# A change to a kernel

A Trainium2 kernel in raw Bass. Each change is traced through the code before it is run; then its result is given, and at the end why.

## The inputs

From the reference program:

~~~python
D_MODEL = 1024
BATCH = 1
SEQ = 1024
DEPTH = 1
CHUNK = 64
N_META = 16
SSD_PAD = (-N_META) % CHUNK
D_MIX = 2 * D_MODEL
D_A = D_MIX // 4
D_B = D_MIX // 2
D_C = D_MIX // 4
CONV_A_K = 3
SSM_HEAD_DIM = 64
SSM_HEADS = D_B // SSM_HEAD_DIM
SSM_GROUPS = 2
SSM_HPG = SSM_HEADS // SSM_GROUPS
SSM_STATE = 128
SSM_CONV_K = 4
CONF_K = 31
NORM_EPS = 1e-6
LN_EPS = 1e-5
IN_SIZES = [D_A, D_A, D_A, D_A,
            D_B, D_B, SSM_GROUPS * SSM_STATE, SSM_GROUPS * SSM_STATE, SSM_HEADS,
            D_C, D_C, D_C]
N_IN = int(sum(IN_SIZES))
IN_SPLITS = [int(v) for v in np.cumsum(IN_SIZES)[:-1]]
kernel_name = "hybrid_conv_ssd_conformer_trunk"
_drawn_inputs = setup_inputs
def setup_inputs(seed: int = 0) -> dict:
    key = jax.random.key(seed)
    ks = jax.random.split(key, 20)
    f32 = jnp.float32
    x = jax.random.normal(ks[0], (BATCH, SEQ, D_MODEL), f32)
    meta = jax.random.normal(ks[1], (N_META, D_MODEL), f32)
    pre_g = 1.0 + 0.05 * jax.random.normal(ks[2], (DEPTH, D_MODEL), f32)
    post_g = 1.0 + 0.05 * jax.random.normal(ks[3], (DEPTH, D_MODEL), f32)
    w_in = jax.random.normal(ks[4], (DEPTH, D_MODEL, N_IN), f32) * D_MODEL ** -0.5
    w_out = jax.random.normal(ks[5], (DEPTH, D_MIX, D_MODEL), f32) * D_MIX ** -0.5
    conv_a_w = jax.random.normal(ks[6], (DEPTH, CONV_A_K, D_A), f32) * CONV_A_K ** -0.5
    n_xbc = D_B + 2 * SSM_GROUPS * SSM_STATE
    ssm_conv_w = jax.random.normal(ks[7], (DEPTH, SSM_CONV_K, n_xbc), f32) * SSM_CONV_K ** -0.5
    ssm_conv_b = 0.02 * jax.random.normal(ks[8], (DEPTH, n_xbc), f32)
    dt0 = jnp.exp(jax.random.uniform(ks[9], (DEPTH, SSM_HEADS), f32, math.log(1e-3), math.log(1e-1)))
    dt_bias = dt0 + jnp.log(-jnp.expm1(-dt0))
    a_log = jnp.log(jax.random.uniform(ks[10], (DEPTH, SSM_HEADS), f32, 1.0, 16.0))
    d_skip = 1.0 + 0.1 * jax.random.normal(ks[11], (DEPTH, SSM_HEADS), f32)
    ssm_norm_g = 1.0 + 0.05 * jax.random.normal(ks[12], (DEPTH, D_B), f32)
    conf_conv_w = jax.random.normal(ks[13], (DEPTH, CONF_K, D_C), f32) * CONF_K ** -0.5
    conf_conv_b = 0.02 * jax.random.normal(ks[14], (DEPTH, D_C), f32)
    conf_ln_g = 1.0 + 0.05 * jax.random.normal(ks[15], (DEPTH, D_C), f32)
    conf_ln_b = 0.02 * jax.random.normal(ks[16], (DEPTH, D_C), f32)
    return {"x": x, "meta": meta, "pre_g": pre_g, "post_g": post_g, "w_in": w_in, "w_out": w_out,
            "conv_a_w": conv_a_w, "ssm_conv_w": ssm_conv_w, "ssm_conv_b": ssm_conv_b,
            "dt_bias": dt_bias, "a_log": a_log, "d_skip": d_skip, "ssm_norm_g": ssm_norm_g,
            "conf_conv_w": conf_conv_w, "conf_conv_b": conf_conv_b,
            "conf_ln_g": conf_ln_g, "conf_ln_b": conf_ln_b}
def setup_inputs(seed=0):
    import zlib
    import numpy as np
    out = dict(_drawn_inputs(seed))
    spreads = {}
    factors = {'ssm_conv_b': 3.322,
     'conf_conv_b': 8.0,
     'conf_ln_g': 5.828,
     'conf_ln_b': 27.045,
     'ssm_norm_g': 3.367}
    for name, (base, spread) in spreads.items():
        noise = np.random.default_rng([zlib.crc32(name.encode()), seed]).standard_normal(out[name].shape)
        drawn = base * np.exp(spread * noise) if base else spread * noise
        out[name] = __import__('jax').numpy.asarray(drawn.astype(out[name].dtype))
    for name, factor in factors.items():
        out[name] = (out[name] * factor).astype(out[name].dtype)
    return out
~~~

## The kernel

This version passes the check below. Parts that the changes do not touch are left out, as marked.

~~~python
from contextlib import ExitStack
import concourse.bass as bass
from concourse import mybir
ALU = mybir.AluOpType
ACT = mybir.ActivationFunctionType
F32 = mybir.dt.float32
F32R = mybir.dt.float32r
P = 128
D = 1024
META = 16
SEQ = 1024
L = META + SEQ
KD = D // P
TOK = SEQ // P
D_A = D_C = 512
D_B = 1024
N_A, N_B, N_C = D_A // P, D_B // P, D_C // P
N_Y = N_A + N_B + N_C
HEADS, HD = 16, 64
GROUPS = 2
HPG = HEADS // GROUPS
GT = N_B // GROUPS
KA, KS, KC = 3, 4, 31
HALF = 512
NORM_EPS, LN_EPS = 1e-6, 1e-5
FULL = [(0, 348), (348, 346), (694, 346)]
REAL = [(META, HALF), (META + HALF, HALF)]
CREDIT = 1
class Phase:
    def __init__(self, before, rounds, slots, chunks, banks=None):
        self.rounds, self.slots, self.chunks = rounds, slots, chunks
        self.tile0 = before.tile0 + before.rounds * len(before.slots) if before else 0
        self.chunk0 = before.chunk0 + before.rounds * before.per_round if before else 0
# ... lines 34 to 36 left out
    def tile(self, i, p):
        return self.tile0 + i * len(self.slots) + p
    def chunk(self, i, q):
        return self.chunk0 + i * self.per_round + q
    def first(self, p):
        return sum(map(len, self.chunks[:p]))
# ... lines 43 to 45 left out
PH_FIRST = Phase(None, 1, [0, 1, 2], [FULL] * 3)
PH_XC = Phase(PH_FIRST, 3, [0, 1, 2, 0, 1], [FULL] * 5)
PH_X3 = Phase(PH_XC, 1, [0, 1, 2], [FULL] * 3)
PH_AS = Phase(PH_X3, 4, [0, 1, 0, 1], [FULL, FULL, REAL, REAL], [0, 1, 2, 0, 1, 2, 0, 1, 2, 3])
# ... lines 50 to 52 left out
BY_TOKEN = (6, 7)
# ... lines 54 to 56 left out
PRM = {}
# ... lines 58 to 60 left out
    PRM[_name] = (sum(n for _, n in PRM.values()), _n)
N_PRM = sum(n for _, n in PRM.values())
def hybrid_mixer_kernel(nc, xT, x, w_tiles, params, post_g, acum_dram, out):
    ctx = ExitStack()
    BASE = 288
    def at(name, offset, shape, dtype=F32):
        return nc.alloc_sbuf_tensor_at(name, shape, dtype, offset=4 * (BASE + offset))
    h_hi = at("h_hi", 0, [P, KD, L], F32R)
# ... lines 69 to 76 stand in the diff
    lo_a = at("lo_a", YA, [P, N_A, SEQ], F32R)
    lo_b = at("lo_b", XBC, [P, N_B, L], F32R)
    lo_c = at("lo_c", YC, [P, N_C, SEQ], F32R)
# ... lines 80 to 82 left out
    w_raw = at("w_raw", o, [P, 3, 1024])
    w_lo = at("w_lo", o, [P, 3, 1024], F32R)
    w_hi = at("w_hi", o + 3072, [P, 3, 1024], F32R)
# ... lines 86 to 92 stand in the diff
                        ("credits", [P, 16])]:
        n = 1
        for s in shape[1:]:
# ... lines 96 to 98 left out
    ones_d, ones_c, ones, tri, ident, mask4 = (small[n] for n in ("ones_d", "ones_c", "ones", "tri", "ident", "mask4"))
    prm, cur_ssm, cur_conf, cur_a = (small[n] for n in ("prm", "cur_ssm", "cur_conf", "cur_a"))
    dts, cur_dt, a_neg, dt_dec, r_b, ssq, ssq0, r_out, r_in, r_c, credits = (
        small[n] for n in ("dts", "cur_dt", "a_neg", "dt_dec", "r_b", "ssq", "ssq0", "r_out", "r_in", "r_c", "credits"))
    W = o
    x_in = at("x_in", KD * L, [P, KD, L])
# ... lines 105 to 121 stand in the diff
    ea = at("ea", W + 4096, [P, N_B, P])
    xd = [at("xd0", W + 5120, [P, HPG, HD]), at("xd1", W + 8368, [P, HPG, HD])]
    xdd = [at("xdd0", W + 5632, [P, HPG, HD]), at("xdd1", W + 8880, [P, HPG, HD])]
# ... lines 125 to 127 left out
    ytmp = at("ytmp", W + 9392, [P, GT, P])
# ... lines 129 to 131 left out
    sqs = at("sqs", W + 3072, [P, SEQ])
    csq = at("csq", W + 4096, [P, N_C, SEQ])
    diag_c = at("diag_c", W + 8192, [P, TOK, P])
# ... lines 135 to 144 stand in the diff
        return ctx.enter_context(nc.semaphore(name))
    prm_in, w_in = sem("prm_in"), [sem(f"w_in{s}") for s in range(3)]
    xch_in = [sem(f"xch_in{n}") for n in range(3)]
    consts = sem("consts")
    sq_done, stat_done, sd_done, diag_done, rbc_done, hn_done, hhi_done, h_ready = map(
        sem, ("sq_done", "stat_done", "sd_done", "diag_done", "rbc_done", "hn_done", "hhi_done", "h_ready"))
    whi_done, wlo_done = sem("whi_done"), sem("wlo_done")
    in_done, in_evac = sem("in_done"), sem("in_evac")
    dve_step = sem("dve_step")
    dtT_done, dt_abs, dt_act, sp_abs, dt_den, dt_ready = map(
# ... lines 155 to 161 stand in the diff
    turn_done, bcb_done, xd_done, m_done, scan_done, y_done, st_done = map(
        sem, ("turn_done", "bcb_done", "xd_done", "m_done", "scan_done", "y_done", "st_done"))
    au_done, aconv_done, ab_done, ya_done = map(sem, ("au_done", "aconv_done", "ab_done", "ya_done"))
    cmean_done, cmid_done, csq_done, cvar_done, csd_done, cdiag_done, crbc_done, cnorm_done, csilu_done, yc_done = map(
        sem, ("cmean_done", "cmid_done", "csq_done", "cvar_done", "csd_done", "cdiag_done", "crbc_done",
              "cnorm_done", "csilu_done", "yc_done"))
    zb_done, sqs_done, bms_done, bsd_done, rb_done = map(sem, ("zb_done", "sqs_done", "bms_done", "bsd_done", "rb_done"))
    yhi_done, ylo_done, out_done, pass_done, part_done, sum_done = map(
        sem, ("yhi_done", "ylo_done", "out_done", "pass_done", "part_done", "sum_done"))
    ssq_done, ssq0_done, osd_done, x_tm_in, pg_in, scaled_done, fin_done, saved = (
        sem("ssq_done"), sem("ssq0_done"), sem("osd_done"), [sem("x_tm_in0"), sem("x_tm_in1")], sem("pg_in"),
# ... lines 173 to 191 left out
    def _(eng):
        def load_w(slot, tile):
            src = w_tiles[tile] if isinstance(tile, int) else w_tiles[bass.ds(tile, 1)].rearrange("o p n -> p (o n)")
# ... lines 195 to 200 left out
        def next_w(ph, i, p):
            eng.wait_ge(in_done, ph.chunk(i, ph.first(p)))
            last = p + 1 == len(ph.slots)
# ... lines 204 to 212 left out
        eng.dma_start(acum_dram, acum_rows[:]).then_inc(rows_saved, 16)
        eng.wait_ge(rows_saved, 16)
        eng.wait_ge(scan_done, CREDIT)
        def load_decays(m):
            for g in range(GROUPS):
# ... lines 218 to 223 stand in the diff
                eng.dma_start(ea[HD * h:HD * (h + 1)], src.partition_broadcast(HD)).then_inc(ea_in, 16)
        with eng.Fori(0, PH_AS.rounds) as j:
            load_decays(j * 2)
# ... lines 227 to 275 left out
        eng.affine_select(out=ident[:], in_=ident[:], compare_op=ALU.not_equal, fill=1.0, base=0,
                          pattern=[[-1, P]], channel_multiplier=1).then_inc(consts, 1)
        eng.affine_select(out=tri[:], in_=tri[:], compare_op=ALU.is_ge, fill=0.0, base=0,
                          pattern=[[1, P]], channel_multiplier=-1).then_inc(consts, 1)
        eng.affine_select(out=mask4[:, 2:4, :], in_=mask4[:, 2:4, :], compare_op=ALU.is_ge, fill=0.0, base=0,
                          pattern=[[0, 2], [1, P]], channel_multiplier=-1).then_inc(consts, 1)
    @block.scalar
    def _(eng):
# ... lines 284 to 287 left out
        def split_next(ph, i, p):
            if p + 1 < len(ph.slots):
                split_w(ph.slots[p + 1], ph.loads(i, p + 1))
            else:
                split_w(0, ph.loads0[0] + (i + 1) * ph.slots.count(0) + 1)
        def evac(ph, i, q, dst, func=ACT.Copy, rows=P, bias=0.0):
            p = next(p for p in range(len(ph.slots) - 1, -1, -1) if q >= ph.first(p))
            a, w = ph.chunks[p][q - ph.first(p)]
            eng.wait_ge(in_done, ph.chunk(i, q) + 1)
            act(dst, ps[0:rows, ph.banks[q], 0:w], func, bias=bias).then_inc(in_evac, 1)
# ... lines 298 to 303 left out
        def rms(n):
            eng.wait_ge(stat_done, n + 1)
            act(r_in[:, 3 * n:3 * n + 3], ps[:, bO, 3 * n:3 * n + 3], ACT.Sqrt, bias=prm_col("norm_eps")).then_inc(sd_done, 1)
        def head_in(n):
            a, w = FULL[n]
            eng.wait_ge(hn_done, n + 1)
            act(h_hi[:, :, a:a + w], x_in[:, :, a:a + w], ACT.Copy).then_inc(hhi_done, 1)
        def first_out(n):
            a, w = FULL[n]
# ... lines 313 to 319 stand in the diff
        split_w(0, 1)
        rms(0)
        squares(1)
# ... lines 323 to 333 left out
        split_w(0, 2)
        eng.wait_ge(dt_abs, 1)
        act(sp[1][:], sp[0][:], ACT.Abs).then_inc(sp_abs, 1)
# ... lines 337 to 386 stand in the diff
                    act(e[g][:], e[g][:], ACT.Exp).then_inc(exp_done, 1)
            def exp_off(m):
# ... lines 389 to 395 stand in the diff
                a, w = FULL[q]
                lo, s = max(a, META - PAD_A), META - PAD_A
                eng.wait_ge(in_done, ph.chunk(j, q) + 1)
                act(t1[:, lo - s:a + w - s], ps[:, ph.banks[q], lo - a:w], ACT.Copy).then_inc(in_evac, 1)
                if q == 1:
                    exps(m)
            exp_off(m)
            split_next(ph, j, 1)
            eng.wait_ge(ab_done, CREDIT + j)
# ... lines 405 to 412 stand in the diff
                a, w = REAL[q]
                evac(ph, j, 6 + q, t2[:, a:a + w])
                if q == 0:
# ... lines 416 to 499 left out
    def _(eng):
        mm = eng.matmul
# ... lines 502 to 509 left out
        def chunk(ph, i, p, q, bank, a, w):
            if q == ph.first(p):
                eng.wait_ge(wlo_done, ph.tile(i, p) + 1)
            eng.wait_ge(in_evac, ph.chunk(i, q) - 2)
            products(ph.slots[p], bank, a, w)
        def tile(ph, i, p, between=()):
            for n, (a, w) in enumerate(ph.chunks[p]):
                q = ph.first(p) + n
                chunk(ph, i, p, q, ph.banks[q], a, w)
                if n < len(between) and between[n]:
                    between[n]()
# ... lines 521 to 528 left out
        def spread(n):
            eng.wait_ge(diag_done, n + 1)
            for c, a in enumerate(stat_tokens(0, FULL[n][1])):
                last = mm(ps[:, 4 + n, a:a + P], ones[:], diag_in[:, c, :], start=True, stop=True)
            last.then_inc(rbc_done, 1)
        def first(n, p):
            eng.wait_ge(h_ready, n + 1)
            if n == 0:
                eng.wait_ge(wlo_done, p + 1)
            else:
                eng.wait_ge(in_evac, 3 * n + p - 2)
            products(p, p, *FULL[n])
# ... lines 541 to 552 left out
        eng.wait_ge(in_evac, 8)
        eng.transpose(ps[0:META, bO, 0:HEADS], dt_cm[:, 0:META], ident[0:HEADS, 0:HEADS])
        for m in range(TOK):
            last = eng.transpose(ps[:, bO, HEADS * (m + 1):HEADS * (m + 2)], dt_cm[:, META + m * P:META + (m + 1) * P],
                                 ident[0:HEADS, 0:HEADS])
        last.then_inc(dtT_done, 1)
# ... lines 559 to 597 stand in the diff
                last.then_inc(turn_done, 1)
            def scan(m, g):
                eng.wait_ge(m_done, m * GROUPS + g + 1)
                eng.wait_ge(y_done, CREDIT + m * GROUPS + g)
# ... lines 602 to 604 left out
                if g == 0:
                    eng.wait_ge(bcb_done, m + 1)
                eng.wait_ge(st_done, m * GROUPS + g + 1)
                for t in range(GT):
                    mm(ps[:, bO, P * t:P * (t + 1)],
                       state[:, HPG * g + 2 * t:HPG * g + 2 * t + 2, :].rearrange("p h d -> p (h d)"),
                       bc_st[:, 2 + g, :], start=True, stop=True)
# ... lines 612 to 622 stand in the diff
            for n in range(N_C):
                last = mm(ps[:, bX + h, :], ones_c[:], y_c[:, n, HALF * h:HALF * (h + 1)], start=(n == 0), stop=(n == N_C - 1))
        last.then_inc(cmean_done, 1)
        tile(PH_Z0, 0, 0)
        tile(PH_Z0, 0, 1)
        eng.wait_ge(csq_done, N_C)
        for t in range(TOK):
            for n in range(N_C):
                last = mm(ps[:, bX, t:t + 1], csq[:, n, P * t:P * (t + 1)], ones_c[:, 0:1], start=(n == 0), stop=(n == N_C - 1))
        last.then_inc(cvar_done, 1)
        tile(PH_Z0, 0, 2)
        eng.wait_ge(cdiag_done, 1)
        for h in range(2):
            last = mm(ps[:, bY + h, :], ones[:], diag_c[:, 4 * h:4 * h + 4, :].rearrange("p t l -> p (t l)"), start=True, stop=True)
# ... lines 637 to 641 left out
        for t in range(TOK):
            last = mm(ps[:, bX, t:t + 1], sqs[:, P * t:P * (t + 1)], ones_d[:, 0:1], start=True, stop=True)
# ... lines 644 to 646 left out
        with eng.Fori(0, 2) as h:
# ... lines 648 to 654 left out
            for n in range(BY_TOKEN[0]):
                eng.wait_ge(wlo_done, PH_OUT.tile(h, n) + 1)
                for kk in range(2):
                    opens, closes = (n, kk) in ((0, 0), (4, 0)), (n, kk) == (3, 1)
                    eng.wait_ge(ylo_done, 2 * n + kk + 1)
                    for t in range(TOK):
# ... lines 661 to 667 left out
                        last = out_products(n, kk, t, opens, closes)
# ... lines 669 to 674 left out
            for t in range(TOK):
                for n in BY_TOKEN:
                    for kk in range(2):
                        last = out_products(n, kk, t, closes=(n, kk) == (BY_TOKEN[1], 1))
                last.then_inc(pass_done, 1)
    @block.vector
    def _(eng):
        class Steps:
            def __init__(self):
                self.done, self.i, self.per, self.n = 0, None, 0, 0
            def enter(self, i, per):
                self.done, self.i, self.per, self.n = self.done + self.n, i, per, 0
# ... lines 687 to 707 stand in the diff
            eng.wait_ge(sd_done, n + 1)
            step(eng.reciprocal(r, r))
# ... lines 710 to 712 left out
            eng.tensor_tensor(diag_in[:], ident[:].unsqueeze(1).broadcast_to([P, 3, P]),
                              r.unsqueeze(2).broadcast_to([P, 3, P]), ALU.mult).then_inc(diag_done, 1)
        def normal(n):
            a, w = FULL[n]
            eng.wait_ge(rbc_done, n + 1)
            for k in range(KD):
                last = eng.scalar_tensor_tensor(x_in[:, k, a:a + w], x_in[:, k, a:a + w], prm_col("pre_g", k), ps[:, 4 + n, 0:w],
# ... lines 720 to 735 left out
        rest_w(2, 2)
        rest_in(1)
# ... lines 738 to 753 stand in the diff
        eng.tensor_copy(sp[0][:, HEADS:NDT], ps[:, bO, HEADS:NDT]).then_inc(dt_abs, 1)
        eng.wait_ge(dt_abs, 1)
# ... lines 756 to 774 left out
        step(eng.scalar_tensor_tensor(dt_all, sp[3][:], 2.0, sp[5][:], ALU.mult, ALU.add))
        after()
# ... lines 777 to 838 stand in the diff
        step(eng.tensor_copy(flat[3], ps[:, bX, 256:256 + NDT]))
# ... lines 840 to 863 stand in the diff
            m = j * 2
            def segs(m, g):
                eng.wait_ge(e_in[g], m * 16 + 16)
                for h in range(HPG):
                    ins = eng.tensor_scalar(e[g][:, h, :], e[g][:, h, :], cur_dt[:, 1, HPG * g + h:HPG * g + h + 1], 0.0,
                                            ALU.subtract, ALU.min)
# ... lines 870 to 878 stand in the diff
                eng.wait_ge(xd_done, CREDIT + m * GROUPS + g + 1)
                step(eng.tensor_tensor(xdd[g][:], xd[g][:], cur_dt[:, 2, hs].unsqueeze(2).broadcast_to([P, HPG, HD]), ALU.mult))
                eng.wait_ge(exp_done, m * GROUPS + g + 1)
                eng.wait_ge(bcb_done, m + 1)
                eng.tensor_tensor(e[g][:], e[g][:], b_cb[:, 2 + g, :].unsqueeze(1).broadcast_to([P, HPG, P]), ALU.mult).then_inc(m_done, 1)
            def current(m):
                eng.wait_ge(st_done, m * GROUPS + 1)
                step(eng.tensor_copy(cur_dt[:], dts[:, :, bass.ds(m + 1, 1), :].rearrange("p a o h -> p a (o h)")))
                after()
            def finish(m, g):
                eng.wait_ge(scan_done, CREDIT + m * GROUPS + g + 1)
# ... lines 890 to 895 left out
                step(eng.tensor_tensor(ytmp[:], ytmp[:], ps[:, bY, :].rearrange("p (t l) -> p t l", t=GT), ALU.add))
                eng.tensor_tensor(st, st, ps[:, bS, :].rearrange("p (h d) -> p h d", d=HD), ALU.add).then_inc(st_done, 1)
# ... lines 898 to 912 stand in the diff
            current(m + 1)
            segs(m + 1, 0)
            segs(m + 1, 1)
            rest_next(ph, j, 2)
            step(eng.tensor_copy(cur_a[:, 0:KA], prm[:, bass.ds(j * KA + PRM["conv_a"][0], KA)]))
            eng.wait_ge(in_evac, ph.chunk(j, 6))
            s = META - PAD_A
# ... lines 920 to 925 stand in the diff
            step(eng.tensor_scalar(ya, t1[:, 0:SEQ], cur_a[:, 0:1], None, ALU.mult))
            after()
            step(eng.scalar_tensor_tensor(ya, t1[:, 1:1 + SEQ], cur_a[:, 1:2], ya, ALU.mult, ALU.add))
            after()
            eng.scalar_tensor_tensor(ya, t1[:, 2:2 + SEQ], cur_a[:, 2:3], ya, ALU.mult, ALU.add).then_inc(aconv_done, 1)
            rest_next(ph, j, 3)
# ... lines 932 to 937 stand in the diff
            eng.wait_ge(ab_done, CREDIT + j + 1)
            eng.tensor_tensor(ya, ya, t1[:, 0:SEQ], ALU.mult).then_inc(ya_done, 1)
        steps.leave(PH_AS.rounds)
        eng.wait_ge(cmean_done, 1)
        for n in range(N_C):
            eng.tensor_tensor(y_c[:, n, :], y_c[:, n, :], banks(bX, 2), ALU.subtract).then_inc(cmid_done, 1)
# ... lines 944 to 1055 left out
        at, n = PRM[name]
# ... lines 1057 to 1063 left out
    at = PRM["gain"][0] + N_A
# ... lines 1065 to 1080 left out
~~~

## The check

Each version is built for the chip and then run in the instruction-level simulator with its race detector on. The run must end, and the outputs must be finite and agree with the reference within bounds. A version can fail by a data race, a semaphore race, a deadlock, NaN or inf, wrong values, a read of memory that it has not written, or a refusal by the build. The simulator fills memory that was never written with NaN and refuses most reads of bytes that still belong to an earlier tile.

## Change 1, to the kernel above

~~~diff
--- before.py
+++ after.py
@@ -69,8 +69,14 @@
     h_lo = at("h_lo", KD * L, [P, KD, L], F32R)
     y_hi = at("y_hi", 0, [P, N_Y, SEQ], F32R)
     o = 2 * KD * L
-    YA, XBC = o, o + N_A * SEQ
+    PAD_C = KC - 1 - META
+    U_STRIDE = (PAD_C + L + 7) // 8 * 8
+    U_BEFORE = 3 * U_STRIDE - 3 * SEQ
+    U = o
+    YA = U + U_BEFORE
+    XBC = U + 4 * U_STRIDE
     YC = XBC + 12 * L
+    u4 = at("u4", U, [P, 4 * U_STRIDE])
     y_a = at("y_a", YA, [P, N_A, SEQ])
     xbc = at("xbc", XBC, [P, 12, L])
     y_c = at("y_c", YC, [P, N_C, SEQ])
@@ -86,7 +92,7 @@
     o += 6144
     small = {}
     for name, shape in [("ones_d", [P, P]), ("ones_c", [P, P]), ("ones", [P, P]), ("tri", [P, P]), ("ident", [P, P]),
-                        ("mask4", [P, 4, P]), ("prm", [P, N_PRM]), ("cur_ssm", [P, 8]), ("cur_conf", [P, KC + 1]),
+                        ("mask4", [P, 4, P]), ("prm", [P, N_PRM]), ("cur_ssm", [P, 3 * (KS + 1)]), ("cur_conf", [P, KC + 1]),
                         ("cur_a", [P, 4]), ("dts", [P, 4, TOK + 1, HEADS]), ("cur_dt", [P, 4, HEADS]),
                         ("a_neg", [P, HEADS]), ("dt_dec", [P, HEADS]), ("r_b", [P, TOK]), ("ssq", [P, 2 * TOK]),
                         ("ssq0", [P, TOK]), ("r_out", [P, TOK]), ("r_in", [P, 9]), ("r_c", [P, TOK]),
@@ -105,17 +111,16 @@
     sq_in = at("sq_in", 0, [P, KD, L])
     diag_in = at("diag_in", W + 8384, [P, 3, P])
     dt_cm = at("dt_cm", W + 9088, [HEADS, L])
-    acum_rows = at("acum_rows", W, [HEADS, SEQ])
+    acum_rows = at("acum_rows", W + 8368, [HEADS, SEQ])
     NDT = (TOK + 1) * HEADS
     sp = [at(f"sp{n}", W + 10144 + NDT * n, [P, NDT]) for n in range(6)]
-    xr = [at(f"xr{b}", W + 1048 * b, [P, KS - 1 + L]) for b in range(2)]
-    acc = [at(f"acc{b}", W + 2096 + 1040 * b, [P, L]) for b in range(2)]
-    PAD_C = KC - 1 - META
-    UC = [W + 4176, W + 8368]
-    uc2 = at("uc", UC[0], [P, UC[1] - UC[0] + PAD_C + L])
-    sg = at("sg", W + 5232, [P, L])
+    xr = [at(f"xr{b}", W + 1048 * b, [P, KS - 1 + L]) for b in range(3)]
+    acc = [at(f"acc{b}", W + 3144 + 1040 * b, [P, L]) for b in range(3)]
+    sg = at("sg", W + 6272, [P, L])
+    odd = at("odd", W + 7312, [P, SEQ])
+    b_meta = at("b_meta", W + 6272, [META, GROUPS, P])
+    xdt0 = at("xdt0", W + 7312, [META, HEADS, HD])
     e = [at(f"e{g}", W + 1024 * g, [P, HPG, P]) for g in range(2)]
-    xdt0 = at("xdt0", W + 1024, [META, HEADS, HD])
     xs_st = at("xs_st", W + 2048, [P, N_B, P])
     bc_st = at("bc_st", W + 3072, [P, 4, P])
     b_cb = at("b_cb", W + 3584, [P, 4, P])
@@ -135,10 +140,10 @@
     ob = at("ob", W, [P, TOK, D])
     branches = [at(f"branches{b}", W + 8192 + 512 * b, [P, HALF]) for b in range(2)]
     junk = at("junk", W + 9216, [P, HALF])
-    pg = at("pg", W + 10240, [P, D])
+    pg = at("pg", W + 9728, [P, D])
     x_tm = at("x_tm", N_A * SEQ, [P, TOK, D])
     ps = ctx.enter_context(nc.psum_tensor("ps", [P, 8, HALF], F32))
-    bX, bS, bY, bO = 4, 5, 6, 7
+    bB, bX, bS, bY, bO = 3, 4, 5, 6, 7
     def prm_col(name, j=0, n=1):
         return prm[:, PRM[name][0] + j:PRM[name][0] + j + n]
     def sem(name):
@@ -155,7 +160,7 @@
         sem, ("dtT_done", "dt_abs", "dt_act", "sp_abs", "dt_den", "dt_ready"))
     cum_done, cum_copied, diff_done, dec_done, cumT_done, rows_ready, rows_saved = map(
         sem, ("cum_done", "cum_copied", "diff_done", "dec_done", "cumT_done", "rows_ready", "rows_saved"))
-    metaT_done, meta_ready = map(sem, ("metaT_done", "meta_ready"))
+    meta_ready = sem("meta_ready")
     ssm_conv, ssm_silu, u_done, conf_done = map(sem, ("ssm_conv", "ssm_silu", "u_done", "conf_done"))
     e_in, ea_in = [sem("e_in0"), sem("e_in1")], sem("ea_in")
     staged, seg_done, exp_done, ea_exp = map(sem, ("staged", "seg_done", "exp_done", "ea_exp"))
@@ -218,6 +223,7 @@
                 eng.wait_ge(scan_done, CREDIT + m * GROUPS)
                 src = acum_dram[HPG * g:HPG * (g + 1), bass.ds(m * P, P)]
                 eng.dma_start(e[g][:], src.partition_broadcast(P)).then_inc(e_in[g], 16)
+            eng.wait_ge(ssm_silu, CREDIT + 12)
             eng.wait_ge(y_done, CREDIT + m * GROUPS)
             for h in range(2):
                 src = acum_dram[h:HEADS:2, bass.ds(m * P, P)]
@@ -313,7 +319,7 @@
             for p, (dst, func, rows, bias) in enumerate([
                     (sg[:, a:a + w], ACT.Sigmoid, P, 0.0),
                     (dt_cm[:, a:a + w], ACT.Identity, HEADS, prm[0:HEADS, PRM["dt_bias"][0]:PRM["dt_bias"][0] + 1]),
-                    (uc2[:, PAD_C + a:PAD_C + a + w], ACT.Copy, P, 0.0)]):
+                    (u4[:, PAD_C + a:PAD_C + a + w], ACT.Copy, P, 0.0)]):
                 eng.wait_ge(in_done, 3 * n + p + 1)
                 act(dst, ps[0:rows, p, 0:w], func, bias=bias).then_inc(in_evac, 1)
         squares(0)
@@ -337,50 +343,47 @@
         eng.wait_ge(sp_abs, 1)
         act(sp[2][:], sp[1][:], ACT.Exp, scale=-1.0).then_inc(dt_act, 1)
         act(a_neg[:], prm_col("a_log", 0, HEADS), ACT.Exp).then_inc(dt_act, 1)
-        def gate_tile(ph, i, p, n):
-            split_next(ph, i, p)
-            eng.wait_ge(u_done, n)
+        def ssm_tile(ph, i, r, n, between=None):
+            split_next(ph, i, n)
+            eng.wait_ge(ssm_conv, CREDIT + 3 * r)
             for q, (a, w) in enumerate(FULL):
-                evac(ph, i, ph.first(p) + q, sg[:, a:a + w], ACT.Sigmoid)
-        def value_tile(ph, i, p, n, where):
-            split_next(ph, i, p)
-            for q, (a, w) in enumerate(FULL):
-                evac(ph, i, ph.first(p) + q, uc2[:, bass.ds(where + (PAD_C + a), w)])
-        def ssm_tile(ph, i, r, n):
-            split_next(ph, i, n)
-            eng.wait_ge(ssm_conv, CREDIT + 3 * r + (1 if n == 2 else 0))
-            for q, (a, w) in enumerate(FULL):
-                evac(ph, i, 3 * n + q, xr[n % 2][:, KS - 1 + a:KS - 1 + a + w])
+                evac(ph, i, 3 * n + q, xr[n][:, KS - 1 + a:KS - 1 + a + w])
+                if q == 0 and between:
+                    between()
         def ssm_act(r, n):
             eng.wait_ge(ssm_conv, CREDIT + 3 * r + n + 1)
-            act(xbc[:, bass.ds(3 * r + n, 1), :].rearrange("p o l -> p (o l)"), acc[n % 2][:], ACT.Silu).then_inc(ssm_silu, 1)
+            act(xbc[:, bass.ds(3 * r + n, 1), :].rearrange("p o l -> p (o l)"), acc[n][:], ACT.Silu).then_inc(ssm_silu, 1)
         with eng.Fori(0, PH_XC.rounds) as i:
-            ssm_tile(PH_XC, i, i, 0)
-            ssm_tile(PH_XC, i, i, 1)
-            ssm_act(i, 0)
-            ssm_tile(PH_XC, i, i, 2)
+            ph = PH_XC
+            ssm_tile(ph, i, i, 0)
+            ssm_tile(ph, i, i, 1)
+            ssm_tile(ph, i, i, 2, lambda: ssm_act(i, 0))
             ssm_act(i, 1)
-            gate_tile(PH_XC, i, 3, i + 1)
-            ssm_act(i, 2)
-            eng.wait_ge(conf_done, CREDIT + i)
-            value_tile(PH_XC, i, 4, i + 1, ((i + 1) % 2) * (UC[1] - UC[0]))
+            split_next(ph, i, 3)
+            eng.wait_ge(u_done, i + 1)
+            for q, (a, w) in enumerate(FULL):
+                evac(ph, i, 9 + q, sg[:, a:a + w], ACT.Sigmoid)
+            split_next(ph, i, 4)
+            for q, (a, w) in enumerate(FULL):
+                evac(ph, i, 12 + q, u4[:, bass.ds((i + 1) * U_STRIDE + (PAD_C + a), w)])
+                if q == 0:
+                    ssm_act(i, 2)
         ssm_tile(PH_X3, 0, 3, 0)
-        ssm_tile(PH_X3, 0, 3, 1)
-        ssm_act(3, 0)
-        ssm_tile(PH_X3, 0, 3, 2)
-        ssm_act(3, 1)
-        ssm_act(3, 2)
         eng.wait_ge(diff_done, 1)
         act(dts[:, 2], dts[:, 2], ACT.Exp).then_inc(dec_done, 1)
         act(dts[:, 3], dts[:, 3], ACT.Exp).then_inc(dec_done, 1)
+        ssm_tile(PH_X3, 0, 3, 1, lambda: ssm_act(3, 0))
+        ssm_tile(PH_X3, 0, 3, 2, lambda: ssm_act(3, 1))
+        ssm_act(3, 2)
         eng.wait_ge(ssm_silu, CREDIT + 12)
         with eng.Fori(0, PH_AS.rounds) as j:
             ph = PH_AS
-            def stage(m):
+            def stage_x(m):
+                eng.wait_ge(turn_done, CREDIT + m * GROUPS)
+                act(xs_st[:], xbc[:, 0:N_B, bass.ds(m * P + META, P)], ACT.Copy).then_inc(staged, 1)
+            def stage_bc(m):
                 eng.wait_ge(scan_done, CREDIT + m * GROUPS)
-                eng.wait_ge(y_done, CREDIT + m * GROUPS)
                 act(bc_st[:], xbc[:, N_B:12, bass.ds(m * P + META, P)], ACT.Copy).then_inc(staged, 1)
-                act(xs_st[:], xbc[:, 0:N_B, bass.ds(m * P + META, P)], ACT.Copy).then_inc(staged, 1)
             def exps(m):
                 for g in range(GROUPS):
                     eng.wait_ge(seg_done, m * GROUPS + g + 1)
@@ -389,7 +392,8 @@
                 eng.wait_ge(ea_in, (m + 1) * 32)
                 act(ea[:], ea[:], ACT.Exp).then_inc(ea_exp, 1)
             m = j * 2
-            stage(m)
+            stage_x(m)
+            stage_bc(m)
             split_next(ph, j, 0)
             eng.wait_ge(ya_done, CREDIT + j)
             for q in range(3):
@@ -405,8 +409,10 @@
             for q in range(3):
                 a, w = FULL[q]
                 evac(ph, j, 3 + q, t2[:, a:a + w])
+                if q == 0:
+                    stage_x(m + 1)
                 if q == 1:
-                    stage(m + 1)
+                    stage_bc(m + 1)
             split_next(ph, j, 2)
             eng.wait_ge(au_done, j + 1)
             for q in range(2):
@@ -559,39 +565,44 @@
         with eng.Fori(0, PH_XC.rounds) as i:
             for p in range(5):
                 tile(PH_XC, i, p)
-        for p in range(3):
-            tile(PH_X3, 0, p)
-        eng.wait_ge(dt_ready, 1)
-        mm(ps[:, bX, 0:NDT], tri[:], sp[3][:], start=True, stop=True)
-        mm(ps[:, bX, 256:256 + NDT], ones[:], sp[3][:], start=True, stop=True).then_inc(cum_done, 1)
-        eng.wait_ge(ssm_silu, CREDIT + 12)
-        for g in range(GROUPS):
-            eng.transpose(ps[0:META, bO, P * g:P * (g + 1)], xbc[:, N_B + g, 0:META], ident[:])
-        for t in range(GT):
-            last = eng.transpose(ps[0:META, 3, P * t:P * (t + 1)], xbc[:, t, 0:META], ident[:])
-        eng.wait_ge(cum_copied, 1)
-        for m in range(TOK):
-            last = eng.transpose(ps[0:HEADS, bS + m // 4, P * (m % 4):P * (m % 4 + 1)], dts[:, 1, m + 1, :], ident[:])
-        last.then_inc(cumT_done, 1)
-        eng.wait_ge(diff_done, 1)
-        for t in range(GT):
-            last = eng.transpose(ps[0:META, bX, P * t:P * (t + 1)], xbc[:, GT + t, 0:META], ident[:])
-        last.then_inc(metaT_done, 1)
-        eng.wait_ge(meta_ready, 1)
+        def cumulate():
+            eng.wait_ge(dt_ready, 1)
+            mm(ps[:, bX, 0:NDT], tri[:], sp[3][:], start=True, stop=True)
+            mm(ps[:, bX, 256:256 + NDT], ones[:], sp[3][:], start=True, stop=True).then_inc(cum_done, 1)
+        def turn_cumulated():
+            eng.wait_ge(cum_copied, 1)
+            for m in range(TOK):
+                last = eng.transpose(ps[0:HEADS, bS + m // 4, P * (m % 4):P * (m % 4 + 1)], dts[:, 1, m + 1, :], ident[:])
+            last.then_inc(cumT_done, 1)
+        def turn_meta():
+            eng.wait_ge(ssm_silu, CREDIT + N_B + GROUPS)
+            eng.wait_ge(diff_done, 1)
+            for g in range(GROUPS):
+                eng.transpose(ps[0:META, bO, P * g:P * (g + 1)], xbc[:, N_B + g, 0:META], ident[:])
+            for t in range(N_B):
+                last = eng.transpose(ps[0:META, bB + t // GT, P * (t % GT):P * (t % GT + 1)], xbc[:, t, 0:META], ident[:])
+            last.then_inc(turn_done, 1)
+        tile(PH_X3, 0, 0, [cumulate, turn_cumulated])
+        tile(PH_X3, 0, 1)
+        tile(PH_X3, 0, 2, [turn_meta])
+        eng.wait_ge(meta_ready, 1 + GROUPS)
         eng.wait_ge(rows_ready, 1)
         for g in range(GROUPS):
-            last = mm(ps[:, bS + g, :], b_cb[0:META, g, :], xdt0[:, HPG * g:HPG * (g + 1), :].rearrange("p h d -> p (h d)"),
+            last = mm(ps[:, bS + g, :], b_meta[:, g, :], xdt0[:, HPG * g:HPG * (g + 1), :].rearrange("p h d -> p (h d)"),
                       start=True, stop=True)
         last.then_inc(scan_done, 1)
         with eng.Fori(0, PH_AS.rounds) as j:
-            def turn(m, g):
+            def turn(m, g, first=False):
                 if g == 0:
                     eng.wait_ge(staged, 2 * m + 2)
-                    eng.wait_ge(st_done, m * GROUPS + 1)
+                    if first:
+                        eng.wait_ge(in_evac, PH_AS.chunk(j, 0))
+                    else:
+                        eng.wait_ge(bcb_done, m)
                     for b in range(GROUPS):
-                        eng.transpose(ps[:, bS, P * b:P * (b + 1)], bc_st[:, b, :], ident[:])
+                        eng.transpose(ps[:, bB, P * b:P * (b + 1)], bc_st[:, b, :], ident[:])
                     for b in range(GROUPS):
-                        last = mm(ps[:, bS, P * (2 + b):P * (3 + b)], bc_st[:, b, :], bc_st[:, 2 + b, :], start=True, stop=True)
+                        mm(ps[:, bB, P * (2 + b):P * (3 + b)], bc_st[:, b, :], bc_st[:, 2 + b, :], start=True, stop=True)
                 eng.wait_ge(xd_done, CREDIT + m * GROUPS + g)
                 for t in range(GT):
                     last = eng.transpose(ps[:, bX, P * t:P * (t + 1)], xs_st[:, GT * g + t, :], ident[:])
@@ -612,11 +623,11 @@
                 mm(ps[:, bS, :], b_cb[:, g, :], xdd[g][:].rearrange("p h d -> p (h d)"),
                    start=True, stop=True).then_inc(scan_done, 1)
             m = j * 2
-            tile(PH_AS, j, 0, [lambda: turn(m, 0), lambda: turn(m, 1), None])
+            tile(PH_AS, j, 0, [lambda: turn(m, 0, True), lambda: turn(m, 1), None])
             tile(PH_AS, j, 1, [lambda: scan(m, 0), lambda: scan(m, 1), lambda: turn(m + 1, 0)])
             tile(PH_AS, j, 2, [lambda: turn(m + 1, 1), None])
             tile(PH_AS, j, 3, [lambda: scan(m + 1, 0), lambda: scan(m + 1, 1)])
-        eng.wait_ge(conf_done, CREDIT + N_C)
+        eng.wait_ge(conf_done, 3 + PH_AS.rounds)
         eng.wait_ge(st_done, 2 * TOK + 1)
         eng.wait_ge(y_done, CREDIT + 2 * TOK)
         for h in range(2):
@@ -687,21 +698,21 @@
             def leave(self, rounds):
                 assert self.n == self.per, (self.n, self.per)
                 self.done, self.i, self.n = self.done + rounds * self.per, None, 0
-            def value(self):
-                v = self.done + self.n
+            def value(self, n=None):
+                v = self.done + (self.n if n is None else n)
                 return v if self.i is None else self.i * self.per + v
         steps = Steps()
         def step(ins):
             ins.then_inc(dve_step, 1)
             steps.n += 1
-        def after():
-            eng.wait_ge(dve_step, steps.value())
+        def after(n=None):
+            eng.wait_ge(dve_step, steps.value(n))
         def rest_w(slot, tile):
             eng.wait_ge(whi_done, tile + 1)
             eng.tensor_tensor(w_lo[:, slot, :], w_raw[:, slot, :], w_hi[:, slot, :].bitcast(F32), ALU.subtract).then_inc(wlo_done, 1)
         def rest_next(ph, i, p):
             rest_w(ph.slots[p + 1] if p + 1 < len(ph.slots) else 0, ph.tile(i, p + 1))
-        for n, s in enumerate((y_done, xd_done, ssm_conv, conf_done, ya_done, ab_done, zb_done, sum_done)):
+        for n, s in enumerate((y_done, xd_done, ssm_conv, ya_done, ab_done, zb_done, sum_done)):
             eng.memset(credits[:, n:n + 1], 0.0).then_inc(s, 1)
         def inverse(n):
             r = r_in[:, 3 * n:3 * n + 3]
@@ -738,16 +749,17 @@
         inverse(2)
         normal(2)
         rest_in(2)
-        for b in range(2):
+        for b in range(3):
             step(eng.memset(xr[b][:, 0:KS - 1], 0.0))
-            step(eng.memset(uc2[:, UC[b] - UC[0]:UC[b] - UC[0] + PAD_C], 0.0))
-        def gated(evacuated, n, buf):
+        for n in range(N_C):
+            step(eng.memset(u4[:, U_STRIDE * n:U_STRIDE * n + PAD_C], 0.0))
+        def gated(evacuated, n):
             eng.wait_ge(in_evac, evacuated)
-            u = uc2[:, bass.ds(buf + PAD_C, L)]
+            u = u4[:, bass.ds(n * U_STRIDE + PAD_C, L)]
             eng.tensor_tensor(u, u, sg[:], ALU.mult).then_inc(u_done, 1)
             eng.wait_ge(u_done, n + 1)
         rest_w(0, PH_XC.tile0)
-        gated(PH_XC.chunk0, 0, 0)
+        gated(PH_XC.chunk0, 0)
         eng.wait_ge(dtT_done, 1)
         eng.wait_ge(consts, 10)
         step(eng.tensor_copy(sp[0][0:META, 0:HEADS], ps[0:META, bO, 0:HEADS]))
@@ -777,62 +789,85 @@
         eng.wait_ge(dt_act, 2)
         eng.scalar_tensor_tensor(sp[3][:].rearrange("p (c h) -> p c h", h=HEADS), dts[:, 0], -1.0,
                                  a_neg[:].unsqueeze(1).broadcast_to([P, TOK + 1, HEADS]), ALU.mult, ALU.mult).then_inc(dt_ready, 1)
-        def conf_start(r):
-            step(eng.tensor_copy(cur_conf[:], prm[:, bass.ds(r * (KC + 1) + PRM["conf_w"][0], KC + 1)]))
-        def conf_taps(r, k0, k1):
-            dst = y_c[:, bass.ds(r, 1), :].rearrange("p o l -> p (o l)")
-            buf = (r % 2) * (UC[1] - UC[0])
-            for k in range(k0, k1):
-                src = uc2[:, bass.ds(buf + k, SEQ)]
-                after()
-                if k == 0:
-                    step(eng.tensor_scalar(dst, src, cur_conf[:, 0:1], cur_conf[:, KC:KC + 1], ALU.mult, ALU.add))
-                elif k < KC - 1:
-                    step(eng.scalar_tensor_tensor(dst, src, cur_conf[:, k:k + 1], dst, ALU.mult, ALU.add))
-                else:
-                    eng.scalar_tensor_tensor(dst, src, cur_conf[:, k:k + 1], dst, ALU.mult, ALU.add).then_inc(conf_done, 1)
-        def ssm_taps(ph, i, r, n):
-            step(eng.tensor_copy(cur_ssm[:, 0:KS + 1], prm[:, bass.ds(r * (3 * (KS + 1)) + (PRM["ssm_w"][0] + n * (KS + 1)), KS + 1)]))
+        XC_TAPS = 28
+        AS_TAPS = (KC - 3) // PH_AS.rounds
+        conf_at = [0, 0, 0, 0]
+        def conf_tap(i, k, conf_w):
+            dst = odd[:] if k % 2 else y_c[:, bass.ds(i, 1), :].rearrange("p o l -> p (o l)")
+            src = u4[:, bass.ds(i * U_STRIDE + k, SEQ)]
+            after(conf_at[k % 2])
+            if k == 0:
+                step(eng.tensor_scalar(dst, src, conf_w[:, 0:1], conf_w[:, KC:KC + 1], ALU.mult, ALU.add))
+            elif k == 1:
+                step(eng.tensor_scalar(dst, src, conf_w[:, 1:2], None, ALU.mult))
+            else:
+                step(eng.scalar_tensor_tensor(dst, src, conf_w[:, k:k + 1], dst, ALU.mult, ALU.add))
+            conf_at[k % 2] = steps.n
+        def late_tap(r, k):
+            w = prm_col("conf_w", r * (KC + 1), KC + 1)
+            dst, src = y_c[:, r, :], u4[:, U_STRIDE * r + k:U_STRIDE * r + k + SEQ]
+            after(conf_at[r])
+            if k == 0:
+                ins = eng.tensor_scalar(dst, src, w[:, 0:1], w[:, KC:KC + 1], ALU.mult, ALU.add)
+            else:
+                ins = eng.scalar_tensor_tensor(dst, src, w[:, k:k + 1], dst, ALU.mult, ALU.add)
+            if k == KC - 1:
+                ins.then_inc(conf_done, 1)
+            else:
+                step(ins)
+                conf_at[r] = steps.n
+        ssm_at = [0]
+        def ssm_start(ph, i, r, n):
             eng.wait_ge(in_evac, ph.chunk(i, 3 * n + 3))
-            eng.wait_ge(ssm_silu, CREDIT + 3 * r + (1 if n == 2 else 0))
-            src, dst = xr[n % 2], acc[n % 2][:]
-            after()
-            step(eng.tensor_scalar(dst, src[:, 0:L], cur_ssm[:, 0:1], cur_ssm[:, KS:KS + 1], ALU.mult, ALU.add))
-            for k in range(1, KS - 1):
-                after()
-                step(eng.scalar_tensor_tensor(dst, src[:, k:k + L], cur_ssm[:, k:k + 1], dst, ALU.mult, ALU.add))
-            after()
-            eng.scalar_tensor_tensor(dst, src[:, KS - 1:KS - 1 + L], cur_ssm[:, KS - 1:KS], dst, ALU.mult, ALU.add).then_inc(ssm_conv, 1)
-        XC_STEPS = 1 + (KC - 1) + 3 * KS
+            eng.wait_ge(ssm_silu, CREDIT + 3 * r)
+        def ssm_tap(n, k, ssm_w):
+            dst, src, w = acc[n][:], xr[n][:, k:k + L], ssm_w[:, n * (KS + 1):(n + 1) * (KS + 1)]
+            after(ssm_at[0])
+            if k == 0:
+                step(eng.tensor_scalar(dst, src, w[:, 0:1], w[:, KS:KS + 1], ALU.mult, ALU.add))
+            elif k < KS - 1:
+                step(eng.scalar_tensor_tensor(dst, src, w[:, k:k + 1], dst, ALU.mult, ALU.add))
+            else:
+                eng.scalar_tensor_tensor(dst, src, w[:, k:k + 1], dst, ALU.mult, ALU.add).then_inc(ssm_conv, 1)
+            ssm_at[0] = steps.n
+        XC_STEPS = 3 + XC_TAPS + 3 * (KS - 1)
         with eng.Fori(0, PH_XC.rounds) as i:
             steps.enter(i, XC_STEPS)
             ph = PH_XC
+            step(eng.tensor_copy(cur_conf[:], prm[:, bass.ds(i * (KC + 1) + PRM["conf_w"][0], KC + 1)]))
+            eng.wait_ge(ssm_conv, CREDIT + 3 * i)
+            step(eng.tensor_copy(cur_ssm[:], prm[:, bass.ds(i * (3 * (KS + 1)) + PRM["ssm_w"][0], 3 * (KS + 1))]))
+            conf_at[0:2] = [steps.n, steps.n]
+            ssm_at[0] = steps.n
+            for k in range(0, 3):
+                conf_tap(i, k, cur_conf)
             rest_next(ph, i, 0)
-            conf_start(i)
-            conf_taps(i, 0, 8)
-            rest_next(ph, i, 1)
-            ssm_taps(ph, i, i, 0)
-            conf_taps(i, 8, 15)
-            rest_next(ph, i, 2)
-            ssm_taps(ph, i, i, 1)
-            conf_taps(i, 15, 22)
-            rest_next(ph, i, 3)
-            ssm_taps(ph, i, i, 2)
-            conf_taps(i, 22, KC)
+            for k in range(3, 8):
+                conf_tap(i, k, cur_conf)
+            for n in range(3):
+                ssm_start(ph, i, i, n)
+                for k in range(KS):
+                    ssm_tap(n, k, cur_ssm)
+                    conf_tap(i, 8 + KS * n + k, cur_conf)
+                    if k == 1:
+                        rest_next(ph, i, n + 1)
+            for k in range(20, 24):
+                conf_tap(i, k, cur_conf)
             rest_next(ph, i, 4)
-            gated(ph.chunk(i, 15), i + 1, ((i + 1) % 2) * (UC[1] - UC[0]))
+            for k in range(24, XC_TAPS):
+                conf_tap(i, k, cur_conf)
+            after()
+            yc = y_c[:, bass.ds(i, 1), :].rearrange("p o l -> p (o l)")
+            step(eng.tensor_tensor(yc, yc, odd[:], ALU.add))
+            gated(ph.chunk(i, 15), i + 1)
         steps.leave(PH_XC.rounds)
+        conf_at[:] = [steps.n] * N_C
+        ssm_w = prm_col("ssm_w", 9 * (KS + 1), 3 * (KS + 1))
         ph = PH_X3
+        for k in range(2):
+            late_tap(3, k)
+            late_tap(k, XC_TAPS)
         rest_next(ph, 0, 0)
-        conf_start(3)
-        conf_taps(3, 0, 8)
-        rest_next(ph, 0, 1)
-        ssm_taps(ph, 0, 3, 0)
-        conf_taps(3, 8, 15)
-        rest_next(ph, 0, 2)
-        ssm_taps(ph, 0, 3, 1)
-        conf_taps(3, 15, 19)
-        ssm_taps(ph, 0, 3, 2)
         eng.wait_ge(cum_done, 1)
         flat = [dts[:, n].rearrange("p c h -> p (c h)") for n in range(4)]
         eng.tensor_copy(flat[1], ps[:, bX, 0:NDT]).then_inc(cum_copied, 1)
@@ -840,24 +875,37 @@
         eng.wait_ge(cum_copied, 1)
         after()
         eng.tensor_tensor(flat[2], flat[3], flat[1], ALU.subtract).then_inc(diff_done, 1)
+        late_tap(3, 2)
+        late_tap(2, XC_TAPS)
         eng.wait_ge(cumT_done, 1)
         eng.tensor_copy(acum_rows[:], ps[0:HEADS, bS:bS + 2, :].rearrange("p b c -> p (b c)")).then_inc(rows_ready, 1)
         eng.wait_ge(dec_done, 2)
         step(eng.tensor_tensor(dt_dec[0:META, :], dts[0:META, 0, 0, :], dts[0:META, 2, 0, :], ALU.mult))
-        eng.wait_ge(metaT_done, 1)
-        step(eng.tensor_copy(b_cb[0:META, 0:2, :].rearrange("p g n -> p (g n)"), ps[0:META, bO, 0:2 * P]))
-        after()
-        for g, b in enumerate((3, bX)):
-            ins = eng.tensor_tensor(xdt0[:, HPG * g:HPG * (g + 1), :], ps[0:META, b, :].rearrange("p (h d) -> p h d", d=HD),
-                                    dt_dec[0:META, HPG * g:HPG * (g + 1)].unsqueeze(2).broadcast_to([META, HPG, HD]), ALU.mult)
-            if g:
-                ins.then_inc(meta_ready, 1)
-            else:
-                step(ins)
+        ssm_start(ph, 0, 3, 0)
+        for k in range(KS):
+            ssm_tap(0, k, ssm_w)
+            if k < 3:
+                late_tap(k, XC_TAPS + 1)
+            if k == 1:
+                rest_next(ph, 0, 1)
+        ssm_start(ph, 0, 3, 1)
+        for k in range(KS):
+            ssm_tap(1, k, ssm_w)
+            if k < 3:
+                late_tap(k, XC_TAPS + 2)
+        eng.wait_ge(turn_done, CREDIT)
+        eng.tensor_copy(b_meta[:].rearrange("p g n -> p (g n)"), ps[0:META, bO, 0:2 * P]).then_inc(meta_ready, 1)
+        for g in range(GROUPS):
+            eng.tensor_tensor(xdt0[:, HPG * g:HPG * (g + 1), :], ps[0:META, bB + g, :].rearrange("p (h d) -> p h d", d=HD),
+                              dt_dec[0:META, HPG * g:HPG * (g + 1)].unsqueeze(2).broadcast_to([META, HPG, HD]),
+                              ALU.mult).then_inc(meta_ready, 1)
+        rest_next(ph, 0, 2)
+        ssm_start(ph, 0, 3, 2)
+        for k in range(KS):
+            ssm_tap(2, k, ssm_w)
         eng.wait_ge(scan_done, CREDIT)
         eng.tensor_copy(state[:].rearrange("p h d -> p (h d)"), banks(bS, 2)).then_inc(st_done, 1)
-        conf_taps(3, 19, KC)
-        AS_STEPS = 2 * (1 + GROUPS * (1 + 3)) + 1 + (KA - 1)
+        AS_STEPS = 2 * (1 + GROUPS * (1 + 3)) + 1 + (KA - 1) + 1 + (AS_TAPS - 1)
         with eng.Fori(0, PH_AS.rounds) as j:
             steps.enter(j, AS_STEPS)
             ph = PH_AS
@@ -870,9 +918,9 @@
                 ins.then_inc(seg_done, 1)
             def prepare(m, g):
                 if g == 0:
-                    eng.wait_ge(turn_done, m * GROUPS + 1)
-                    eng.tensor_tensor(b_cb[:], ps[:, bS, :].rearrange("p (a c) -> p a c", a=4), mask4[:], ALU.mult).then_inc(bcb_done, 1)
-                eng.wait_ge(turn_done, m * GROUPS + g + 1)
+                    eng.wait_ge(turn_done, CREDIT + m * GROUPS + 1)
+                    eng.tensor_tensor(b_cb[:], ps[:, bB, :].rearrange("p (a c) -> p a c", a=4), mask4[:], ALU.mult).then_inc(bcb_done, 1)
+                eng.wait_ge(turn_done, CREDIT + m * GROUPS + g + 1)
                 hs = slice(HPG * g, HPG * (g + 1))
                 eng.tensor_tensor(xd[g][:], ps[:, bX, :].rearrange("p (h d) -> p h d", d=HD),
                                   cur_dt[:, 0, hs].unsqueeze(2).broadcast_to([P, HPG, HD]), ALU.mult).then_inc(xd_done, 1)
@@ -898,15 +946,31 @@
                 after()
                 for t in range(GT):
                     dst = xbc[:, GT * g + t, bass.ds(m * P + META, P)]
-                    ins = eng.scalar_tensor_tensor(dst, xs_st[:, GT * g + t, :], prm_col("d_skip", GT * g + t), ytmp[:, t, :],
+                    ins = eng.scalar_tensor_tensor(dst, dst, prm_col("d_skip", GT * g + t), ytmp[:, t, :],
                                                    ALU.mult, ALU.add)
                 ins.then_inc(y_done, 1)
+            def last_conf(k0, k1):
+                dst = y_c[:, 3, :]
+                for k in range(k0, k1):
+                    if k == 0:
+                        step(eng.tensor_copy(cur_conf[:, 0:AS_TAPS], prm[:, bass.ds(j * AS_TAPS + (PRM["conf_w"][0] + 3 * (KC + 1) + 3), AS_TAPS)]))
+                        eng.wait_ge(conf_done, j + 3)
+                        conf_at[3] = steps.n
+                    after(conf_at[3])
+                    ins = eng.scalar_tensor_tensor(dst, u4[:, bass.ds(j * AS_TAPS + (3 * U_STRIDE + 3 + k), SEQ)],
+                                                   cur_conf[:, k:k + 1], dst, ALU.mult, ALU.add)
+                    if k == AS_TAPS - 1:
+                        ins.then_inc(conf_done, 1)
+                    else:
+                        step(ins)
+                        conf_at[3] = steps.n
             current(m)
             segs(m, 0)
             segs(m, 1)
             rest_next(ph, j, 0)
             prepare(m, 0)
             prepare(m, 1)
+            last_conf(0, 2)
             rest_next(ph, j, 1)
             finish(m, 0)
             finish(m, 1)
@@ -920,6 +984,7 @@
             eng.tensor_tensor(t1[:, 0:PAD_A + SEQ], t1[:, 0:PAD_A + SEQ], t2[:, s:L], ALU.mult).then_inc(au_done, 1)
             prepare(m + 1, 0)
             prepare(m + 1, 1)
+            last_conf(2, 4)
             ya = y_a[:, bass.ds(j, 1), :].rearrange("p o l -> p (o l)")
             eng.wait_ge(au_done, j + 1)
             after()
@@ -932,6 +997,7 @@
             eng.wait_ge(in_evac, ph.chunk(j, 8))
             eng.wait_ge(aconv_done, j + 1)
             eng.tensor_tensor(ya, ya, t2[:, META:L], ALU.mult).then_inc(ab_done, 1)
+            last_conf(4, AS_TAPS)
             finish(m + 1, 0)
             finish(m + 1, 1)
             eng.wait_ge(in_evac, ph.chunk(j, 10))
~~~

### Trace

1. Hunks in order.
- Layout: `u4` at U = o, four rows of `U_STRIDE`; `YA` = U+96, `XBC` = U+4·`U_STRIDE`. `cur_ssm` widens to 15 columns.
- Scratch: `acum_rows` moves to W+8368; there are three `xr`, three `acc`, plus `odd`, `b_meta` and `xdt0`; `pg` moves to W+9728. `bB` = 3; `metaT_done` goes.
- Sync queue: `ssm_silu` wait before the `ea` loads.
- Scalar: values evacuate into `u4`; `ssm_tile` takes a callback; `stage` splits into `stage_x` and `stage_bc`.
- Tensor: `cumulate`, `turn_cumulated` and `turn_meta` run inside the PH_X3 tiles; `turn` uses bank 3; the final `conf_done` wait becomes 3+4 = 7.
- Vector: the conv taps are interleaved; row 3's taps from 3 on move into PH_AS through `last_conf`; `finish` reads `dst` in place; the `conf_done` credit goes.

2. Do the early scratch buffers collide? `xr` spans W+0..3139, `acc` W+3144..6264, `sg` W+6272..7312, `odd` W+7312..8336, `acum_rows` W+8368..9392. `e` overlays `xr0` and most of `xr1`; its loads wait for `scan_done` CREDIT, which follows `meta_ready` 3, and that is issued after the last taps on `xr0` and `xr1`. `xs_st` and `bc_st` follow `eng.wait_ge(ssm_silu, CREDIT + 12)`. `ea` at W+4096 overlays `acc0` and `acc1`, and the new `ssm_silu` wait closes it. `xd1` overlays `acum_rows`, but `prepare(m, 0)` waits for `exp_done` first, which follows the `e` load, which follows `rows_saved`. No collision here. `junk` ends at W+9728, where `pg` starts.

3. Do the step counts agree? In PH_XC: two copies, 28 taps, 3·3 counted ssm taps and one add give 40; `XC_STEPS` = 3+28+9 = 40. The taps run 0-2, 3-7, 8-19, 20-23, 24-27. In PH_AS the additions are one copy and six counted taps, matching `+ 1 + (AS_TAPS - 1)` with `AS_TAPS` = 28//4 = 7. Both balance.

4. Can PH_X3 deadlock? `cumulate` follows chunk 0, and `turn_cumulated` follows chunk 1 and needs `cum_copied`. Vector reaches that after `rest_next(ph, 0, 0)`, which needs only scalar's split at the start of `ssm_tile(PH_X3, 0, 3, 0)`. Scalar's exponentials need `diff_done`, which follows `cum_copied`. `turn_meta` needs `ssm_silu` 11, that is rows 0 to 9, and row 9 is `ssm_act(3, 0)`, inside tile 1. Vector's `turn_done` 1 wait comes after the weights of tile 2 are prepared by `rest_next(ph, 0, 1)`. The waits form no cycle.

5. Bank 3 in PH_AS is used by `turn` and by chunk q=9. `turn(m, 0, True)` waits for `in_evac` up to the previous round's last chunk. `turn(m+1, 0)` waits for `bcb_done` m+1, so the mask product of m has read the bank. Before chunk 9, `scan(m + 1, ...)` waits for `m_done`, which follows the second mask product. `turn_done` credits: `stage_x(0)` needs 1, supplied by `turn_meta`; `stage_x(1)` needs 3, supplied by the two turns of m=0. Ordered.

6. Does `finish` reading `dst` still see x? `stage_x` copies block m without altering it, and `finish(m, g)` writes only its own block and group after the turns. The next stage reads block m+1. The values hold.

7. Now `u4` against `y_a`. PAD_C = 30-16 = 14; U_STRIDE = (14+1040+7)//8·8 = 1056; U_BEFORE = 3168-3072 = 96. `u4` row r starts at U+1056r, and `y_a` row j starts at U+96+1024j:
- j=0: U+96..1120
- j=1: U+1120..2144
- j=2: U+2144..3168
- j=3: U+3168..4192.
`u4` row 3 is U+3168..4224. Rows 0 to 2 of `y_a` stop exactly where `u4` row 3 starts; row 3 of `y_a` covers its first 1024 elements.

8. Are `u4` rows 0 to 2 finished before `y_a` row 0 is written? Their taps 28, 29 and 30 are the `late_tap` calls in PH_X3; the last three raise `conf_done` to 3, and `last_conf(0, 2)` waits for `conf_done` j+3 = 3 before `ya` is touched. That overlap is safe.

9. Row 3, by rounds. The source is `u4[:, bass.ds(j * AS_TAPS + (3 * U_STRIDE + 3 + k), SEQ)]`. For j=0, k=0..6 reads row offsets 3..9 upward while `ya` is row 0: disjoint. j=1 and j=2 are disjoint likewise. For j=3 taps 24 to 30 are due. `last_conf(0, 2)` and `last_conf(2, 4)` read taps 24 to 27 before `ya` is written, and the `after()` before the second conv tap does not matter to them. Then `ya = y_a[:, bass.ds(3, 1), :]` is written by `tensor_scalar(ya, t1[:, 0:SEQ], ...)`, two further taps and `eng.tensor_tensor(ya, ya, t2[:, META:L], ALU.mult).then_inc(ab_done, 1)`, all on U+3168..4192. Only then comes `last_conf(4, AS_TAPS)`, reading U+3168+28..U+3168+1052 for k=4, and one and two elements further for k=5 and 6.

10. Does any wait stand between that product and tap k=4? k is not 0, so the `conf_done` wait is skipped. `after(conf_at[3])` waits for `dve_step` up to tap k=3, which was issued before the product. The product increments `ab_done`, and the next vector wait on that, `eng.wait_ge(ab_done, CREDIT + j + 1)`, stands after both `finish` calls. So the product's write and tap 4's read of about 996 shared elements per partition have no semaphore between them. The Trainium skill's VectorE page states that the DRAIN does not make a same-engine read-after-write safe and that the semaphore does; queue order therefore does not close this.

11. Would ordering alone save the numbers? No. Even in strict order, taps 28 to 30 of channel tile 3 would read branch-A values instead of the conformer input. The race is met while the round executes, before any output is compared.

12. Weighing: PH_X3, the step counters, bank 3 and the scratch overlays hold on the printed lines. In the last PH_AS round, `last_conf(4, AS_TAPS)` reads `u4` row 3 after `y_a` row 3 has replaced it, with no wait on `ab_done`. This occurs on every schedule. The race detector should report a data race first. The forecast is a data race.

Verdict before the run: it fails with a data race (chance of passing: 4 in 100).

### Result

The version deadlocked.

~~~text
DeadlockException: Deadlock detected!
simulate(): machine quiescent with 17 timeline(s) still parked — deadlock:
  core 0 I-2034: parked on SemWait { wait: SyncWait { sync_type: semaphore, id: 117, ant_name: Some("wlo_done"), wait_mode: sem_ge_imm, wait_value: Some(21), wait_reg: None }, receive_overhead_ns: 12 }
  core 0 I-216: parked on SemWait { wait: SyncWait { sync_type: semaphore, id: 150, ant_name: Some("scan_done"), wait_mode: sem_ge_imm, wait_value: Some(1), wait_reg: None }, receive_overhead_ns: 0 }
  core 0 I-3965: parked on SemWait { wait: SyncWait { sync_type: semaphore, id: 120, ant_name: Some("dve_step"), wait_mode: sem_ge_imm, wait_value: Some(175), wait_reg: None }, receive_overhead_ns: 7 }
  core 0 I-4786: parked on SemWait { wait: SyncWait { sync_type: semaphore, id: 96, ant_name: Some("barrier_Pool_Activation_PE_DVE_SP_gather"), wait_mode: sem_ge_imm, wait_value: Some(4), wait_reg: None }, receive_overhead_ns: 8 }
[cut]
~~~

## Trying a fix

The vector queue is parked on `dve_step` 175, the tensor queue on `wlo_done` 21, the sync queue on `scan_done` 1; the message is cut after its fourth entry. In PH_XC, `ssm_at[0]` ends at 2+8+7+7+6 = 30. `steps.leave` restarts the count and the change resets `conf_at`, not `ssm_at`. `ssm_tap(0, 0, ssm_w)` therefore waits for base+30 when PH_X3 has issued eight steps; 175 implies a base of 145. `rest_next(ph, 0, 1)`, which supplies 21, never runs, and `scan_done` follows it. A repair must restart the tap count where `conf_at` restarts. Step 9's overwrite is also real: round 3 replaces `u4` row 3 before taps 28 to 30. Those taps must come first, with `conf_done` awaited before `ya`, since moving `y_a` would change the layout.

~~~diff
--- before.py
+++ after.py
@@ -863,4 +863,5 @@
         steps.leave(PH_XC.rounds)
         conf_at[:] = [steps.n] * N_C
+        ssm_at[0] = steps.n
         ssm_w = prm_col("ssm_w", 9 * (KS + 1), 3 * (KS + 1))
         ph = PH_X3
@@ -985,5 +986,6 @@
             prepare(m + 1, 0)
             prepare(m + 1, 1)
-            last_conf(2, 4)
+            last_conf(2, AS_TAPS)
+            eng.wait_ge(conf_done, j + 4)
             ya = y_a[:, bass.ds(j, 1), :].rearrange("p o l -> p (o l)")
             eng.wait_ge(au_done, j + 1)
@@ -998,5 +1000,4 @@
             eng.wait_ge(aconv_done, j + 1)
             eng.tensor_tensor(ya, ya, t2[:, META:L], ALU.mult).then_inc(ab_done, 1)
-            last_conf(4, AS_TAPS)
             finish(m + 1, 0)
             finish(m + 1, 1)
~~~

The first `ssm_tap` wait in PH_X3 becomes the phase's base, which is already reached, so the weights of tile 20 get prepared. Moving three taps keeps `AS_STEPS`; three late taps plus j+1 rounds give exactly j+4, so the new wait can be met and orders the reads before `ya` overwrites them. The remaining risk is in what the deadlock hid: scratch overlays at left-out lines and the later phases. A pass is more likely than not. Chance of passing: 77 in 100.

The patched version passed the check.

The run confirms that the hang is gone and that the outputs agree; the patched version was not run on a chip. The patch cures both faults by the code, but no run tested the two tap hunks without the reset or the reset without them. Given up is the place of three conformer taps after branch A's product: they now precede `ya` in all four rounds, though only round 3 has the overlap. The printed lines show no further place to mend.

## Why change 1 failed

The rule that decides the case is the code's own arithmetic: a queue cannot wait for increments that it issues only later. A chip would hang too. In the passing kernel `ssm_taps` used a plain `after()`, which counts only steps already issued. For the overlay the rule is that the last read of a buffer comes before the write that replaces it. There `uc2` lay in scratch, apart from `y_a`.

The trace in hindsight. Step 3 is true but stopped short: its totals do balance, yet it did not evaluate what `after(n)` waits for. Step 4 then said "The waits form no cycle" without setting the `dve_step` waits against the steps issued by then, and step 12 repeated that the step counters hold. Listing the value of `ssm_at[0]` beside the reset line, which names only `conf_at`, would have shown the hang before the run.

The overlay fault of steps 7 to 11 is real by the code, and step 10 found the missing wait. The deadlock comes in PH_X3, before PH_AS starts, so no run shows how the check would report the overlay. Step 12's "This occurs on every schedule" is therefore false of the version as run, since the hang comes first, and its forecast of a data race failed on the order of events. In the patched version `last_conf(2, AS_TAPS)` reads row 3 before `ya` is written, and `eng.wait_ge(conf_done, j + 4)` orders the write after the taps.

To carry over. When a change stores semaphore marks in Python variables relative to a loop's step counter, recompute every mark at its first use after the counter is reset and compare it with the increments issued by then; a balanced total per round does not show this.
